# A change to a kernel

A Trainium2 kernel in raw Bass. Each change is traced through the code before it is run; then its result is given, and at the end why.

## The inputs

From the reference program:

~~~python
D_MODEL = 1024
BATCH = 1
SEQ = 256
DEPTH = 2
LRU_WIDTH = D_MODEL // 2
LRU_HEADS = 8
LRU_HEAD_DIM = LRU_WIDTH // LRU_HEADS
CONV_WIDTH = 4
LRU_C = 8.0
RWKV_WIDTH = D_MODEL // 2
RWKV_HEAD_DIM = 64
RWKV_HEADS = RWKV_WIDTH // RWKV_HEAD_DIM
DECAY_LORA = 64
AAA_LORA = 64
GATE_LORA = 128
RWKV_IN = 3 * RWKV_WIDTH + DECAY_LORA + AAA_LORA + GATE_LORA
EVEN_IN = 2 * LRU_WIDTH + RWKV_IN
GN_EPS = 64e-5
DIFF_HEAD_DIM = 64
DIFF_HEADS = D_MODEL // (2 * DIFF_HEAD_DIM)
DIFF_V_DIM = 2 * DIFF_HEAD_DIM
QKV_DIM = 2 * DIFF_HEADS * 2 * DIFF_HEAD_DIM + DIFF_HEADS * DIFF_V_DIM
ROPE_DIM = DIFF_HEAD_DIM // 4
ROPE_THETA = 500000.0
Q_BLOCK = 128
FFN_DIM = 2816
N_EXPERTS = 8
TOP_K = 2
EXPERT_DIM = 3584
RMS_EPS = 1e-6
F32 = jnp.float32
GRID_W = 64
CTX_LEN = 256
QBLK = 128
ROPE_THETA_2 = 10000.0
EPS = 1e-6
POOL_GROUPS = 4
POOL_CH = 64
POOL_DIM = POOL_GROUPS * POOL_CH
POOL_WINDOWS = (2, 4, 8, 16)
HEAD_DIM = 64
GQA_HEADS = 12
GQA_KV_HEADS = 4
MLA_HEADS = 8
MLA_V = 64
def setup_inputs(seed=0):
    out = dict(first_inputs(seed))
    for name, value in second_inputs(seed + 1).items():
        if name != "x":
            out[name + "_2"] = value
    return out
def setup_inputs(seed=0):
    import zlib
    import numpy as np
    out = dict(_drawn_inputs(seed))
    spreads = {}
    factors = {'e_gate_a_b': 8.0,
     'e_gate_x_b': 8.0,
     'e_k_k': 4.963,
     'e_k_a': 2.825,
     'e_gn_w': 3.714,
     'e_gn_b': 3.824,
     'o_k_norm': 3.162,
     'o_lambda_q1': 2.693,
     'o_subln': 3.998,
     'ctx_2': 3.295,
     'l0_ada_b_2': 4.057,
     'l0_norm_mix_2': 5.975,
     'l0_norm_ffn_2': 2.684,
     'l0_pool_scale_2': 5.824,
     'l0_q_gain_2': 8.0,
     'l0_k_gain_2': 8.0,
     'l1_ada_b_2': 4.533,
     'l1_norm_mix_2': 8.0,
     'l1_norm_ffn_2': 2.964,
     'l1_mla_q_a_gain_2': 8.0,
     'l1_mla_kv_a_gain_2': 8.0,
     'l1_mla_w_uq_2': 4.619,
     'l1_mla_q_gain_2': 8.0,
     'l1_mla_k_gain_2': 8.0,
     'l1_na_q_gain_2': 8.0,
     'l1_na_k_gain_2': 8.0,
     'l1_na_rpb_2': 40.765}
    for name, (base, spread) in spreads.items():
        noise = np.random.default_rng([zlib.crc32(name.encode()), seed]).standard_normal(out[name].shape)
        drawn = base * np.exp(spread * noise) if base else spread * noise
        out[name] = jnp.asarray(drawn.astype(out[name].dtype))
    for name, factor in factors.items():
        out[name] = (out[name] * factor).astype(out[name].dtype)
    return out
~~~

## The kernel

This version passes the check below. Parts that the changes do not touch are left out, as marked.

~~~python
import math
import numpy as np
import concourse.bass as bass
from concourse import mybir
from contextlib import ExitStack
P = 128
D = 1024
KD = D // P
T = 256
NT = T // P
F_FFN = 2816
N_EXP = 8
F_EXP = 3584
RING = 4
SLOT = 3 * D
FBLK = 128
NB_FFN = F_FFN // FBLK
# ... lines 18 to 26 left out
COLS = 384
# ... lines 28 to 77 left out
def program(nc, x_in, ctx_in, pos_in, pack_in, const_in, band_in, bias_in, stream_in, out):
# ... lines 79 to 83 left out
    ACT = mybir.ActivationFunctionType
    AX = mybir.AxisListType
    MUL, ADD, SUB, MAX, MIN = ALU.mult, ALU.add, ALU.subtract, ALU.max, ALU.min
    ctx = ExitStack()
# ... lines 88 to 96 stand in the diff
        geff = sb("geff", 2 * 2 * 2 * 8)
        small = sb("small", 768)
        ARENA = (nc.sbuf_usable_end - 16512) // 4 - (RING * SLOT + 2 * NT * D + N_PACK + N_CONST + 192 + 64 + 768) - 40
        with nc.sbuf_tensor("arena", [P, ARENA], f32) as arena:
            pass
        PARTS0 = 10240
        LOW = 6144
        r_low = sb("r_low", LOW, f32r)
        r_mid = sb("r_mid", PARTS0 - LOW, f32r)
        r_high = sb("r_high", 29696 - PARTS0, f32r)
        psum = ctx.enter_context(nc.psum_tensor("psum", [P, 8, 512], f32))
        sems = {}
        def sem(name):
            if name not in sems:
                sems[name] = ctx.enter_context(nc.semaphore(name))
            return sems[name]
        w_ready = [sem(f"w_ready{r}") for r in range(RING)]
        w_used = [sem(f"w_used{r}") for r in range(RING)]
# ... lines 115 to 120 left out
        def parts(o, n, spec, **kw):
            base, tile = (0, r_low) if o < LOW else (LOW, r_mid) if o < PARTS0 else (PARTS0, r_high)
            v = tile[:, o - base:o - base + n]
            return v.rearrange(spec, **kw)
# ... lines 125 to 134 left out
        slot_of = [ring[:, r * SLOT:(r + 1) * SLOT] for r in range(RING)]
# ... lines 136 to 141 left out
        O_XN, O_HT, O_W = 0, 2048, 6144
        xn = ar(O_XN, 2048, "p (j d) -> p j d", j=NT)
        hT = ar(O_HT, 4096, "p (k t) -> p k t", k=KD)
        counts = {}
        def step(eng, ins, name):
            ins.then_inc(sem(name), 1)
            counts[name] = counts.get(name, 0) + 1
            eng.wait_ge(sem(name), counts[name])
        def slot_ready(pe, n):
            pe.wait_ge(w_ready[n % RING], 16 * (n // RING + 1))
        def slot_used(eng, n):
            eng.wait_ge(w_used[n % RING], n // RING + 1)
# ... lines 154 to 194 left out
        def norm_dve(dve, k, src, gain, shift, off, meanwhile=None, summed=False, xn=xn, rstd_ctx=None, bank=0, rooted=False, shared=False):
# ... lines 196 to 201 left out
                step(dve, dve.tensor_copy(rstd_ctx, rstd[:, NT:2 * NT]), "dve_step")
# ... lines 203 to 206 left out
            for c in range(KD):
                if c % 2 == 0:
                    dve.wait_ge(sem("norm_tr"), 4 * k + c // 2 + 1)
# ... lines 210 to 214 left out
                if c == KD // 2 - 1:
                    ins.then_inc(sem("norm_half"), 1)
            step(dve, ins, "norm_hT")
            if shared:
                dve.sem_inc(sem("norm_half"), 1)
# ... lines 220 to 222 left out
        def rows_hi_act(act, k, gain, hi, name):
            for c in range(KD):
                if c % 2 == 0:
                    act.wait_ge(sem("norm_tr"), 4 * k + c // 2 + 1)
# ... lines 227 to 229 left out
        def rows_lo_dve(dve, src, gain, hi, lo, hi_name, hi0, lo_name, filler, rstd_ctx=None):
# ... lines 231 to 234 left out
                step(dve, dve.tensor_copy(rstd_ctx, rstd[:, NT:2 * NT]), "dve_step")
# ... lines 236 to 242 left out
            dve.sem_inc(sem("norm_half"), 1)
            dve.sem_inc(sem("norm_hT"), 1)
        def ctx_squares_dve(dve):
            dve.wait_ge(sem("ctx_in"), 32)
            for j in range(NT):
                step(dve, dve.tensor_tensor_reduce(xn[:, j, :], xc_tm[:, j, :], xc_tm[:, j, :], 1.0, 0.0, MUL, ADD,
                                                   ss[:, NT + j:NT + j + 1]), "dve_step")
# ... lines 250 to 252 left out
        def norm_pe(pe, k, xn=xn, bank=0):
            pe.wait_ge(sem("norm_xn"), k + 1)
            for c in range(KD):
# ... lines 256 to 258 left out
                if c % 2:
                    ins.then_inc(sem("norm_tr"), 1)
# ... lines 261 to 264 left out
        x_hi, x_lo = [parts(o, 2048, "p (k t) -> p k t", k=KD) for o in (0, 27648)]
# ... lines 266 to 290 left out
        def down_pe(pe, f, at, i, first, last, marks=False):
# ... lines 292 to 325 left out
        def split_act(act, f, at, i):
            r, turn, blk = at
            act.wait_ge(f["ready"][r], turn * 16 + 16)
# ... lines 329 to 333 left out
            act.activation(d_hi[:, i % 4, :], slot_of[r][:, 2 * D:3 * D], ACT.Copy).then_inc(sem(f["name"] + "_w_hi"), 1)
# ... lines 335 to 356 left out
        def split_dve(dve, f, at, i, first=0, end=3):
# ... lines 358 to 397 left out
        def ffn_pe(pe, q, name, spread=None):
            n0 = FIRST[name]
            pe.wait_ge(sem("x_lo"), q + 1)
            blocks_pe(pe, swiglu, n0 % RING, n0 // RING, q * NB_FFN, NB_FFN, spread)
        def ffn_act(act, k, q, name, gain=None):
# ... lines 403 to 406 left out
            else:
                act.wait_ge(sem("norm_tr"), 4 * k + 4)
# ... lines 409 to 415 left out
        def ffn_x_hi_act(act, f, cond, ready=None):
            for half in range(2):
                ks = slice(4 * half, 4 * half + 4)
                if ready:
                    act.wait_ge(sem(("norm_half", "norm_hT")[half]), ready)
                act.activation(f["x_hi"][:, ks, :], hT[:, ks, T * cond:T * cond + T], ACT.Copy).then_inc(sem("x_hi"), 1)
        def ffn_x_lo_dve(dve, f, q, cond):
            for half in range(2):
                ks = slice(4 * half, 4 * half + 4)
                dve.wait_ge(sem("x_hi"), 2 * q + half + 1)
                ins = dve.tensor_tensor(f["x_lo"][:, ks, :], hT[:, ks, T * cond:T * cond + T],
                                        f["x_hi"][:, ks, :].bitcast(f32), SUB)
            ins.then_inc(sem("x_lo"), 1)
# ... lines 429 to 435 left out
        def add_tokens(dve, q, dst, scale_row=None, tmp=None, name="rms_in"):
            for j in range(NT):
                for hf in range(2):
                    if 2 * j + hf < 2 * NT - 1:
                        out_tile_dve(dve)
                    else:
                        dve.wait_ge(sem("ffn_dn"), (q + 1) * NB_FFN)
                    add_half_dve(dve, dst, j, hf, 0, scale_row, tmp, name if hf or name != "rms_in" else "dve_step")
        def out_tile_pe(pe, n0, lhs, j, first, last):
            for hfs in ((0,), (1,)) if last else ((0, 1),):
                for k in range(KD):
                    n = n0 + k // 3
                    if first and k % 3 == 0:
                        slot_ready(pe, n)
                    w = slot_of[n % RING]
# ... lines 451 to 454 left out
                    if last and 1 in hfs and (k % 3 == 2 or k == KD - 1):
                        ins.then_inc(w_used[n % RING], 1)
                if 0 in hfs:
                    ins.then_inc(sem("out_tile"), 1)
# ... lines 459 to 465 stand in the diff
        def split_out(name, lhs, hi, lo, xh, xl, piece0):
            whi, wlo = [parts(o, 7 * D, "p (k n) -> p k n", k=7) for o in (hi, lo)]
            x_hi, x_lo = [parts(o, 2048, "p (k t) -> p k t", k=KD) for o in (xh, xl)]
            return {"n0": FIRST[name], "lhs": lhs, "hi": whi, "lo": wlo, "xh": x_hi, "xl": x_lo, "piece0": piece0}
        def out_weights(f, k):
            return slot_of[(f["n0"] + k // 3) % RING][:, (k % 3) * D:(k % 3) * D + D]
        def out_split_act(act, f, late=None):
            for s in OUT_STEPS:
# ... lines 474 to 477 left out
                else:
                    if s == 1 or s % 3 == 0:
                        slot_ready(act, f["n0"] + s // 3)
                    ins = act.activation(f["hi"][:, s - 1, :], out_weights(f, s), ACT.Copy)
                ins.then_inc(sem("piece_hi"), 1)
        def out_split_dve(dve, f, meanwhile):
            for i, s in enumerate(OUT_STEPS):
                dve.wait_ge(sem("piece_hi"), f["piece0"] + i + 1)
# ... lines 486 to 489 left out
                    ins = dve.tensor_tensor(f["lo"][:, s - 1, :], out_weights(f, s), f["hi"][:, s - 1, :].bitcast(f32), SUB)
                ins.then_inc(sem("piece_lo"), 1)
                if s == 3:
                    meanwhile()
        def out_split_pe(pe, f, spread=None):
# ... lines 495 to 503 left out
            for k in range(BY_BANK):
                if k == 0:
                    slot_ready(pe, f["n0"])
                else:
                    pe.wait_ge(sem("piece_lo"), f["piece0"] + OUT_STEPS.index(k) + 1)
# ... lines 509 to 511 left out
                if k % 3 == 2:
                    ins.then_inc(w_used[(f["n0"] + k // 3) % RING], 1)
                if k == 3 and spread:
                    spread()
            pe.wait_ge(sem("piece_lo"), f["piece0"] + N_OUT_STEPS)
            for j in range(NT):
                for hf in range(2):
                    for k in range(BY_BANK, KD):
                        ins = part(k, j, hf)
                        if k == 5 and j + 1 == NT and hf:
                            ins.then_inc(w_used[(f["n0"] + 1) % RING], 1)
                    if j + 1 == NT and hf:
                        ins.then_inc(w_used[(f["n0"] + 2) % RING], 1)
# ... lines 525 to 537 left out
                step(dve, dve.tensor_tensor(tmp[:, cols], src, scale_row[:, cols], MUL), "dve_step")
                src = tmp[:, cols]
            step(dve, dve.tensor_tensor(dst[:, j, cols], dst[:, j, cols], src, ADD), name)
        def add_tile_dve(dve, dst, j, src, scale_row=None, tmp=None):
            if scale_row is not None:
                step(dve, dve.tensor_tensor(tmp, src, scale_row, MUL), "dve_step")
                src = tmp
            step(dve, dve.tensor_tensor(dst[:, j, :], dst[:, j, :], src, ADD), "dve_step")
# ... lines 546 to 568 left out
        def ada_pe(pe, l, s0, s1):
# ... lines 570 to 573 left out
            for s in range(s0, s1):
# ... lines 575 to 582 left out
                ins.then_inc(w_used[n % RING], 1)
        def ada_rows_act(act, l, slots=ADA_SLOTS):
            slot_used(act, ada_slot(l, slots - 1))
            act.activation(ada_rows[l], psum[:, 6 + l, 0:COLS], ACT.Copy).then_inc(sem("ada_rows"), 1)
# ... lines 587 to 601 left out
                step(dve, dve.tensor_reduce(dst, parts_ps, AX.X, ADD), "dve_step")
            step(dve, dve.tensor_tensor(mod[l], mod[l], b, ADD), "dve_step")
# ... lines 604 to 608 left out
                    step(dve, dve.scalar_tensor_tensor(geff[:, o:o + 8], sc, 1.0, g, ADD, MUL), "dve_step")
        O_PJ, O_PS, O_YT, O_BON, O_GG, O_PR, O_BM, O_KM, O_MISC = 6144, 11864, 15448, 17496, 18520, 19544, 21592, 22616, 23640
        pj = ar(O_PJ, 22 * 260, "p (c t) -> p c t", c=22)
# ... lines 612 to 626 left out
        GVb, Ub = [ar(o, 1024, "p (j n) -> p j n", j=NT) for o in (12288, 13312)]
        WTb = ar(14336, 1024, "p (j c t) -> p j c t", j=NT, c=4)
        mask_c, level_c = ar(27648, 256), ar(27904, 384, "p (l t) -> p l t", l=6)
        eye_c = ar(28288, 64)
# ... lines 631 to 650 stand in the diff
                n = min(3, 22 - 3 * s)
                src = psum[:, 2 * (s % 2):2 * (s % 2) + 2, :].rearrange("p b n -> p (b n)")[:, 0:n * T]
                ins = act.activation(pj[:, 3 * s:3 * s + n, 4:260], src.rearrange("p (c t) -> p c t", c=n), ACT.Copy)
                if s == 2:
                    act.wait_ge(sem("rw_dve"), RW_COLS)
                for cc in range(n):
                    c = 3 * s + cc - 8
                    if c >= 0:
                        ins = act.activation(ps[:, c, :], src[:, cc * T:(cc + 1) * T], ACT.Copy, scale=omu[:, c:c + 1])
                ins.then_inc(sem("e_proj_ev"), 1)
# ... lines 661 to 682 left out
        def cols_dve(dve):
            def S(ins, name="dve_step"):
                step(dve, ins, name)
# ... lines 686 to 705 left out
            dve.wait_ge(sem("lru_act"), 1)
# ... lines 707 to 717 left out
            S(dve.tensor_scalar(spl, lacc, -8.0, None, MUL))
        N_LRU = 4
        u1, u2, u3, u4, u5, u6 = [ar(O_BON + 1024 * i, 1024, "p (c t) -> p c t", c=4) for i in range(6)]
        def lru_dve(dve):
# ... lines 722 to 751 stand in the diff
        def lru_pe(pe):
            pe.wait_ge(sem("lru_dve"), 2)
            for q, name in enumerate(("gate_a", "gate_x")):
                for c in range(4):
# ... lines 756 to 773 stand in the diff
            for c in range(c0, c1):
                step(dve, dve.scalar_tensor_tensor(ps[:, c, :], pj[:, 8 + c, 3:259], vec("e_shift_mu", c), ps[:, c, :],
                                                   MUL, ADD), name if c == c1 - 1 else "dve_step")
        def rwkv_keys_dve(dve):
# ... lines 778 to 783 left out
        def rwkv_in_dve(dve):
            def S(ins, name="dve_step"):
                step(dve, ins, name)
            r, k, v = ps[:, 0:4, :], ps[:, 4:8, :], ps[:, 8:12, :]
            dve.wait_ge(sem("e_proj_ev"), N_EIN)
# ... lines 789 to 1053 left out
            def S(ins, name="dve_step"):
                step(dve, ins, name)
# ... lines 1056 to 1083 left out
            def S(ins, name="dve_step"):
                step(dve, ins, name)
# ... lines 1086 to 1111 left out
        def rwkv_out_pe(pe):
# ... lines 1113 to 1118 left out
            def part(k, j):
# ... lines 1120 to 1126 left out
                if j == 1 and k in (2, 5, 7):
                    ins.then_inc(w_used[n % RING], 1)
# ... lines 1129 to 1143 left out
        def rwkv_out_dve(dve):
            def S(ins, name="dve_step"):
                step(dve, ins, name)
# ... lines 1147 to 1153 left out
            S(dve.reciprocal(t2[:, 0, :], t2[:, 0, :]), "rw_dve")
            dve.wait_ge(sem("head_sum"), VAR_SPREAD)
            S(dve.tensor_tensor(oT, oT, psum[:, 0:2, :].rearrange("p b (c t) -> p (b c) t", c=2), MUL))
            for c in range(4):
# ... lines 1158 to 1163 stand in the diff
            act.activation(t2[:, 0, :], t2[:, 0, :], ACT.Sqrt).then_inc(sem("rw_act"), 1)
        def split_proj(tag, name, widths, tiles, n, hi, lo, x, piece0, done, turn=0, mm0=0):
            ph, pl = [parts(o, n * KD // 2 * COLS, "p (b n) -> p b n", b=n) for o in (hi, lo)]
            return {"tag": tag, "n0": FIRST[name], "widths": widths, "tiles": tiles, "n": n, "hi": ph, "lo": pl, "x": x,
                    "turn": turn,
                    "pieces": 2 * len(widths), "piece0": piece0, "done": done, "mm0": mm0}
        def piece(f, i):
            half, r, w = i % 2, (f["n0"] + i // 2) % RING, KD // 2 * f["widths"][i // 2]
            return slot_of[r][:, half * w:half * w + w], f["hi"][:, i % f["n"], 0:w], f["lo"][:, i % f["n"], 0:w]
        def piece_act(act, f, i):
            src, hi, lo = piece(f, i)
            if i % 2 == 0:
                slot_ready(act, f["n0"] + i // 2)
            before = i - f["n"]
            if before >= 0 and before % 2 == 0:
                act.wait_ge(sem("piece_mm"), f["mm0"] + before // 2 + 1)
            elif before >= 0:
                slot_used(act, f["n0"] + before // 2)
            act.activation(hi, src, ACT.Copy).then_inc(sem("piece_hi"), 1)
        def piece_dve(dve, f, i):
            src, hi, lo = piece(f, i)
            dve.wait_ge(sem("piece_hi"), f["piece0"] + i + 1)
            dve.tensor_tensor(lo, src, hi.bitcast(f32), SUB).then_inc(sem("piece_lo"), 1)
# ... lines 1187 to 1208 left out
        def split_proj_pe(pe, f):
            for s, w in enumerate(f["widths"]):
                if s >= 2:
                    pe.wait_ge(sem(f["tag"] + "_ev"), s - 1)
                for half in range(2):
# ... lines 1214 to 1217 left out
                    pe.wait_ge(sem("piece_lo"), f["piece0"] + i + 1)
# ... lines 1219 to 1226 left out
                    ins.then_inc(w_used[(f["n0"] + s) % RING] if half else sem("piece_mm"), 1)
# ... lines 1228 to 1230 left out
            step(dve, dve.tensor_tensor(sq, v, v, MUL), "dve_step")
            step(dve, dve.tensor_reduce(ssq, sq, AX.X, ADD), "dve_step")
            rstd = inverse_root_dve(dve, ssq, width)
            step(dve, dve.tensor_tensor(v, v, rstd.unsqueeze(2).to_broadcast([P, groups, width]), MUL), "dve_step")
            if gain is not None:
                step(dve, dve.tensor_tensor(v, v, gain.unsqueeze(1).to_broadcast([P, groups, width]), MUL), "dve_step")
        def rope_dve(dve, x1, x2, cos, sin, tmp, shape):
            a, b = tmp
            step(dve, dve.tensor_tensor(a, x1, sin, MUL), "dve_step")
            step(dve, dve.tensor_tensor(b, x2, sin, MUL), "dve_step")
            step(dve, dve.tensor_tensor(x1, x1, cos, MUL), "dve_step")
            step(dve, dve.tensor_tensor(x2, x2, cos, MUL), "dve_step")
            step(dve, dve.tensor_tensor(x1, x1, b, SUB), "dve_step")
            step(dve, dve.tensor_tensor(x2, x2, a, ADD), "dve_step")
# ... lines 1245 to 1254 left out
        pos_i = sb("pos_i", NT, i32)
# ... lines 1256 to 1258 left out
        lam2, nlam = sm("lam2", 2), sm("nlam", 1)
        subg, subc = sm("subg", 128), sm("subc", 1)
        d_mx, d_rs, d_rc = sm("d_mx", 4), sm("d_rs", 4), sm("d_rc", 4)
        junk = sm("junk", 64)
# ... lines 1263 to 1271 stand in the diff
            S(dve.tensor_copy(posf, pos_i[:, :]))
            for j in range(NT):
                S(dve.tensor_scalar(rp_a[:, 8 * j:8 * j + 8], cst("freq"), posf[:, j:j + 1], None, MUL))
            magic = 1.5 * 2.0 ** 23
# ... lines 1276 to 1299 left out
        def diff_dve(dve):
            def S(ins, name="dve_step"):
                step(dve, ins, name)
# ... lines 1303 to 1305 left out
            for s in range(N_QKV):
                for i in next_pieces(qkv_split, s):
                    piece_dve(dve, qkv_split, i)
                if s in (2, 3, 5, 6):
# ... lines 1310 to 1317 left out
                    if j:
                        dve.sem_inc(sem("df_rope"), 1)
# ... lines 1320 to 1400 left out
        def diff_pe(pe):
            split_proj_pe(pe, qkv_split)
            for part in range(2):
                pe.wait_ge(sem("df_rope"), part + 1)
                pe.wait_ge(sem("qkv_ev"), N_QKV - 1 + part)
# ... lines 1406 to 1478 left out
        before = ar(8960, P)
# ... lines 1480 to 1490 left out
        which = ar(10144, 24, "p (n e) -> p n e", e=N_EXP)
# ... lines 1492 to 1517 left out
        def rows_hi(j, ks=slice(0, KD)):
# ... lines 1519 to 1545 left out
        def moe_transpose_pe(pe, at, p, chunks=(), ctx_parts=()):
# ... lines 1547 to 1573 left out
        def moe_pe(pe):
            pe.sem_inc(sem("moe_dn"), AHEAD)
            idle_pe(pe, 3, 5)
            pe.wait_ge(sem("norm_hT"), 4)
# ... lines 1578 to 1641 left out
        def moe_split_act(act, at, p, first=0, end=6, free=True):
# ... lines 1643 to 1657 left out
        def moe_stage_act(act, at, nxt, p, chunks=(), ctx_parts=(), out=None, xe_next=False):
# ... lines 1659 to 1684 left out
        def moe_act(act):
            for c in range(KD):
                if c % 4 < 2:
                    continue
                if c % 2 == 0:
                    act.wait_ge(sem("norm_tr"), 4 * 3 + c // 2 + 1)
# ... lines 1691 to 1703 left out
            def visit(v, more):
                for p in range(1, PAIRS):
# ... lines 1706 to 1708 left out
                    if not more and p == CTX_AT + KD:
                        act.activation(l0_x[1][0], hT[:, :, T:2 * T], ACT.Copy).then_inc(sem("l0_x_hi"), 1)
# ... lines 1711 to 1726 left out
        def moe_xe_dve(dve, v):
# ... lines 1728 to 1734 left out
            dve.tensor_tensor(xe_lo, xe, xe_hi.bitcast(f32), SUB).then_inc(sem("moe_xe"), 1)
        def moe_split_dve(dve, at, p, first=0, end=6):
# ... lines 1737 to 1747 left out
        def moe_stage_dve(dve, at, nxt, p, out=None, xe_next=None):
# ... lines 1749 to 1753 left out
            if xe_next is not None:
                dve.wait_ge(sem("moe_xe_hi"), xe_next + 2)
                dve.tensor_tensor(xe_lo, xe, xe_hi.bitcast(f32), SUB).then_inc(sem("moe_xe"), 1)
# ... lines 1757 to 1781 left out
            def S(ins, name="dve_step"):
                step(dve, ins, name)
# ... lines 1784 to 1817 left out
            def S(ins, name="dve_step"):
                step(dve, ins, name)
# ... lines 1820 to 1833 left out
            def S(ins, name="dve_step"):
                step(dve, ins, name)
# ... lines 1836 to 1845 left out
            def S(ins, name="dve_step"):
                step(dve, ins, name)
# ... lines 1848 to 1901 left out
        def spread_out_dve(dve, q, dst, bank=6):
            dve.wait_ge(sem("spread_ps"), q + 1)
            step(dve, dve.tensor_copy(dst, psum[:, bank:bank + 2, :].rearrange("p b n -> p (b n)")), "spread_ev")
        def spread_dve(dve, q, layer, idx, cond, dst, diag, bank=6):
# ... lines 1906 to 1916 left out
        def attn_pe(pe, units, probs, pT, ready=None):
            u0 = at_n["pe"]
            at_n["pe"] += len(units)
            def scores(n):
# ... lines 1921 to 1923 left out
                if ready and n == ready[0]:
                    pe.wait_ge(sem(ready[1]), ready[2])
# ... lines 1926 to 1995 left out
            def S(ins, name="dve_step"):
                step(dve, ins, name)
# ... lines 1998 to 2023 left out
        gdiag = ar(14336, 1024)
        gtmp = ar(22528, 1024)
        L0_ORDER = (1, 2, 3, 0)
# ... lines 2027 to 2033 stand in the diff
        l0_low = parts(2048, 4096, "p (k t) -> p k t", k=KD)
        l0_x = [(parts(o, 2048, "p (k t) -> p k t", k=KD), l0_low[:, :, T * g:T * g + T]) for g, o in ((0, 26624), (1, 0))]
        l0_xn = ar(24576, 2048, "p (j d) -> p j d", j=NT)
# ... lines 2037 to 2039 left out
        def l0_piece(i):
            half = i % 2
            return slot_of[l0_slot(i // 2) % RING][:, half * HALF:half * HALF + HALF], l0_hi[:, i % 4, :], l0_lo[:, i % 4, :]
        def l0_piece_act(act, i):
            src, hi, lo = l0_piece(i)
            if i % 2 == 0:
                slot_ready(act, l0_slot(i // 2))
            if i >= 4:
                slot_used(act, l0_slot((i - 4) // 2))
            act.activation(hi, src, ACT.Copy).then_inc(sem("piece_hi"), 1)
        def l0_piece_dve(dve, i):
            src, hi, lo = l0_piece(i)
            dve.wait_ge(sem("piece_hi"), L0_PIECE0 + i + 1)
            dve.tensor_tensor(lo, src, hi.bitcast(f32), SUB).then_inc(sem("piece_lo"), 1)
# ... lines 2054 to 2078 left out
        def l0_unit_pe(pe, u):
            q, cond = L0_UNITS[u]
            pe.wait_ge(sem("l0_x_lo"), 1 if cond else 3)
            if q >= 2:
                pe.wait_ge(sem("l0_ev"), L0_UNITS.index((q - 2, cond)) + 1)
            xh, xl = l0_x[cond]
            for half in range(2):
                i = 2 * q + half
                pe.wait_ge(sem("piece_lo"), L0_PIECE0 + i + 1)
# ... lines 2088 to 2098 left out
            else:
                ins.then_inc(w_used[l0_slot(q) % RING], 1)
# ... lines 2101 to 2164 left out
        def l0_act(act):
# ... lines 2166 to 2176 left out
            for half, ready in ((slice(0, 4), "norm_half"), (slice(4, 8), "norm_hT")):
                act.wait_ge(sem(ready), 5)
                act.activation(l0_x[0][0][:, half, :], hT[:, half, 0:T], ACT.Copy).then_inc(sem("l0_x_hi"), 1)
# ... lines 2180 to 2202 left out
        def l0_heads_dve(dve, q):
            def S(ins, name="dve_step"):
                step(dve, ins, name)
# ... lines 2206 to 2220 left out
            dve.sem_inc(sem("l0_heads"), 1)
        def l0_dve(dve):
            def S(ins, name="dve_step"):
                step(dve, ins, name)
# ... lines 2225 to 2266 left out
            dve.sem_inc(sem("x_sum"), 1)
# ... lines 2268 to 2304 left out
        def pair_pe(pe):
            pe.wait_ge(sem("x_lo"), 2)
            for i in range(N_PAIR):
                half = i // NB_FFN
                if i == NB_FFN:
                    pe.wait_ge(sem("x_lo"), 3)
# ... lines 2311 to 2330 left out
        def pair_act(act):
            split_act(act, swiglu, pair_at(0), 0)
            root_act(act, NT)
            act.wait_ge(sem("norm_tr"), 24)
# ... lines 2335 to 2337 left out
            for i in range(N_PAIR):
# ... lines 2339 to 2354 left out
                if i == CTX_TURN + KD:
                    act.wait_ge(sem("pair_ev"), 2 * KD)
                    act.activation(x_hi, ctx_fm, ACT.Copy).then_inc(sem("px_hi"), 1)
# ... lines 2358 to 2371 left out
        def pair_dve(dve):
            for i in range(N_PAIR):
                half = i // NB_FFN
                hidden_dve(dve, swiglu, pair_at(i), i)
                if i == NB_FFN:
                    dve.wait_ge(sem("ffn_dn"), 2 * NB_FFN)
                    for j in range(NT):
                        add_tile_dve(dve, xc_tm, j, psum[:, 2 * j:2 * j + 2, :].rearrange("p b n -> p (b n)"), fB, fp_tmp)
                    dve.sem_inc(sem("pair_sum"), 1)
# ... lines 2381 to 2389 left out
                if i == CTX_TURN + KD:
                    dve.wait_ge(sem("px_hi"), 3)
                    dve.tensor_tensor(x_lo, ctx_fm, x_hi.bitcast(f32), SUB).then_inc(sem("px_lo"), 1)
# ... lines 2393 to 2435 left out
        def l1_piece(i):
            s, half, b = L1_ORDER[i // 2], i % 2, i % 4 if i < 8 else i % 2
            w = KD // 2 * W_L1[s]
            src = slot_of[(n_l1 + s) % RING][:, half * w:half * w + w]
            return src, l1_hi[b // 2][:, b % 2, 0:w], l1_lo[b // 2][:, b % 2, 0:w]
        def l1_piece_act(act, i):
            src, hi, lo = l1_piece(i)
            if i % 2 == 0:
                slot_ready(act, n_l1 + L1_ORDER[i // 2])
            if i < 2:
                act.wait_ge(sem("ffn_gu"), 3 * NB_FFN)
                act.wait_ge(sem("ffn_dn"), 3 * NB_FFN - 2)
# ... lines 2448 to 2454 stand in the diff
        def l1_piece_dve(dve, i):
            src, hi, lo = l1_piece(i)
            dve.wait_ge(sem("piece_hi"), L1_PIECE0 + i + 1)
            dve.tensor_tensor(lo, src, hi.bitcast(f32), SUB).then_inc(sem("piece_lo"), 1)
        def l1_unit_pe(pe, u):
            s, cond, bank = L1_UNITS[u]
            w, i0 = W_L1[s], 2 * L1_ORDER.index(s)
            xh, xl = l1_x[cond]
            for half in range(2):
                i = i0 + half
                pe.wait_ge(sem("piece_lo"), L1_PIECE0 + i + 1)
                src, hi, lo = l1_piece(i)
                for j in range(NT):
                    dst = psum[:, bank + j, 0:w]
                    tk = slice(j * P, (j + 1) * P)
                    for k in range(KD // 2):
                        kk = half * (KD // 2) + k
                        kw = slice(k * w, (k + 1) * w)
# ... lines 2473 to 2475 left out
                if half == 0 and (s, cond) == (4, 0):
                    ins.then_inc(sem("piece_mm"), 1)
            ins.then_inc(sem("l1_mm") if cond else w_used[(n_l1 + s) % RING], 1)
# ... lines 2479 to 2492 left out
        def l1_kv_pe(pe, t):
# ... lines 2494 to 2501 left out
            if t == 3:
                pe.sem_inc(w_used[n % RING], 1)
# ... lines 2504 to 2510 left out
        def l1_q_pe(pe, j, bank):
# ... lines 2512 to 2518 left out
            if j:
                pe.sem_inc(w_used[n % RING], 1)
# ... lines 2521 to 2604 left out
        def l1_act(act):
# ... lines 2606 to 2616 left out
            for half, ready in ((slice(0, 4), "norm_half"), (slice(4, 8), "norm_hT")):
                act.wait_ge(sem(ready), 7)
                act.activation(l1_x[0][0][:, half, :], hT[:, half, 0:T], ACT.Copy).then_inc(sem("px_hi"), 1)
# ... lines 2620 to 2669 left out
            def S(ins, name="dve_step"):
                step(dve, ins, name)
# ... lines 2672 to 2678 left out
        def l1_dve(dve):
            def S(ins, name="dve_step"):
                step(dve, ins, name)
# ... lines 2682 to 2695 left out
            dve.wait_ge(sem("ffn_dn"), 3 * NB_FFN)
            for j in range(NT):
                add_tile_dve(dve, x_tm, j, psum[:, 2 * j:2 * j + 2, :].rearrange("p b n -> p (b n)"), fB, ftmp)
                dve.sem_inc(sem("x_sum"), 1)
# ... lines 2700 to 2702 left out
            for half in range(2):
                ks = slice(4 * half, 4 * half + 4)
# ... lines 2705 to 2712 left out
            dve.sem_inc(sem("l1_dve"), 1)
# ... lines 2714 to 2721 left out
            dve.sem_inc(sem("l1_dve"), 1)
# ... lines 2723 to 2736 left out
            dve.sem_inc(sem("l1_dve"), 1)
# ... lines 2738 to 2743 left out
            dve.sem_inc(sem("l1_dve"), 1)
            dve.wait_ge(sem("l1_ev"), 8)
            l1_rows_dve(dve, columns(0, C_NK, 8, 64), scratch(8, 64), 64, "l1_na_k_gain_2")
            dve.sem_inc(sem("l1_dve"), 1)
# ... lines 2748 to 2752 left out
        def _(sp):
            sp.dma_start(x[:, :], x_in).then_inc(sem("x_in"), 16)
            for dst, src, n in ((const, const_in, N_HEAD), (pack, pack_in, N_VEC)):
                sp.dma_start(dst[:, 0:n], src[:, 0:n]).then_inc(sem("head_in"), 16)
            for r in range(2):
                sp.dma_start(slot_of[r], stream_in[r]).then_inc(w_ready[r], 16)
            for dst, src, n, end in ((const, const_in, N_HEAD, N_CONST), (pack, pack_in, N_VEC, N_PACK)):
# ... lines 2760 to 2767 stand in the diff
                    sp.wait_ge(w_used[r], g)
                    sp.dma_start(slot_of[r], stream_in[g * RING + r]).then_inc(w_ready[r], 16)
            def load_steps(r, n):
                for b in range(2):
                    src = stream_in[n + b][:, 0:2 * D].rearrange("p (g e) -> p g e", g=2)
                    sp.dma_start(slot_of[r][:, b * 12 * P:(b + 1) * 12 * P].rearrange("p (g e) -> p g e", g=2),
                                 src[:, :, 0:6 * P]).then_inc(e_ready[r], 16)
            def load_rest(r, n):
                for b in range(2):
                    src = stream_in[n + b][:, 0:2 * D].rearrange("p (g e) -> p g e", g=2)
                    sp.dma_start(slot_of[r][:, b * 4 * P:(b + 1) * 4 * P].rearrange("p (g e) -> p g e", g=2),
                                 src[:, :, 6 * P:8 * P]).then_inc(e_ready[r], 16)
                for b in range(2):
                    sp.dma_start(slot_of[r][:, (1 + b) * D:(2 + b) * D], stream_in[n + b][:, 2 * D:3 * D])\
                      .then_inc(e_ready[r], 16)
            for r in (0, 2):
                sp.wait_ge(w_used[r], G_MOE)
                load_steps(r, MOE_SLOT0 + r)
                sp.wait_ge(w_used[r + 1], G_MOE)
                load_rest(r + 1, MOE_SLOT0 + r)
            with sp.Fori(1, (N_EXP - 1) * G_EXP) as g:
                for r in (0, 2):
                    sp.wait_ge(e_used[r], g)
                    load_steps(r, g * RING + (MOE_SLOT0 + r))
                    sp.wait_ge(e_used[r + 1], g)
                    load_rest(r + 1, g * RING + (MOE_SLOT0 + r))
            n_visits = moe_count(sp)
            sp.wait_ge(sem("moe_plan"), 2)
            with sp.Fori(N_EXP - 1, n_visits) as v:
                expert = sp.value_load(plan_i[0:1, bass.ds(v + 1, 1)], min_val=0, max_val=N_EXP - 1)
                with sp.Fori(0, G_EXP) as g:
                    for r in (0, 2):
                        sp.wait_ge(e_used[r], v * G_EXP + g)
                        load_steps(r, expert * NB_EXP + g * RING + (MOE_SLOT0 + r))
                        sp.wait_ge(e_used[r + 1], v * G_EXP + g)
                        load_rest(r + 1, expert * NB_EXP + g * RING + (MOE_SLOT0 + r))
            for r in range(RING):
                sp.wait_ge(e_used[r], n_visits * G_EXP)
                sp.dma_start(slot_of[r], stream_in[G_MOE * RING + r]).then_inc(w_ready[r], 16)
            n0 = FIRST["l1_in"]
            g0 = n0 // RING + 1
            with sp.Fori(G_MOE + 1, g0) as g:
                for r in range(RING):
                    sp.wait_ge(w_used[r], g)
                    sp.dma_start(slot_of[r], stream_in[g * RING + r]).then_inc(w_ready[r], 16)
            for n in [*range(g0 * RING, n0 + 4), n0 + 6, n0 + 7, n0 + 4, n0 + 5, *range(n0 + 8, (g0 + 2) * RING)]:
                sp.wait_ge(w_used[n % RING], n // RING)
                sp.dma_start(slot_of[n % RING], stream_in[n]).then_inc(w_ready[n % RING], 16)
            with sp.Fori(g0 + 2, g_end) as g:
                for r in range(RING):
                    sp.wait_ge(w_used[r], g)
                    sp.dma_start(slot_of[r], stream_in[g * RING + r]).then_inc(w_ready[r], 16)
            for b in range(2 * NT):
                sp.wait_ge(sem("x_final"), b + 1)
                sp.dma_start(out[:, 512 * b:512 * b + 512], x[:, 512 * b:512 * b + 512]).then_inc(sem("stored"), 16)
            sp.wait_ge(sem("stored"), 16 * 2 * NT)
# ... lines 2824 to 2852 left out
            norm_pe(pe, 7)
            idle_pe(pe, 7)
            gated_ffn_pe(pe, 5, 3, "l1_ffn")
        @block.scalar
# ... lines 2857 to 2871 stand in the diff
            squares_act(act)
            tokens_root_act(act, 2 * NT)
            ffn_act(act, 1, 0, "e_ffn", lambda c: vec("e_ln_ffn", c))
            squares_act(act)
# ... lines 2876 to 2884 left out
            tokens_root_act(act, NT)
            ffn_act(act, 7, 3, "l1_ffn")
        @block.vector
# ... lines 2888 to 2900 stand in the diff
            def ahead():
                ada_rows_dve(dve)
                first_split_dve(dve, "e_ffn", 0)
            rows_lo_dve(dve, x_tm, lambda c: vec("e_ln_ffn", c), x_hi, x_lo, "x_hi", 0, "x_lo", ahead, ctx_rstd)
            ffn_dve(dve, 0, "e_ffn", None, lambda: ada_mods_dve(dve, 0))
            add_tokens(dve, 0, x_tm)
            rows_lo_dve(dve, x_tm, lambda c: vec("o_ln_mix", c), x_hi, x_lo, "px_hi", 0, "px_lo",
                        lambda: first_pieces_dve(dve, qkv_split, 0, 1))
            dve.wait_ge(sem("ctx_in"), 32)
# ... lines 2910 to 2942 left out
        lo, hi = np.clip(tok - w // 2, 0, T), np.clip(tok - w // 2 + w, 0, T)
        src = np.arange(T)[:, None]
# ... lines 2945 to 2976 left out
        at = 0
# ... lines 2978 to 3050 left out
~~~

## The check

Each version is built for the chip and then run in the instruction-level simulator with its race detector on. The run must end, and the outputs must be finite and agree with the reference within bounds. A version can fail by a data race, a semaphore race, a deadlock, NaN or inf, wrong values, a read of memory that it has not written, or a refusal by the build. The simulator fills memory that was never written with NaN and refuses most reads of bytes that still belong to an earlier tile.

## Change 1, to the kernel above

~~~diff
--- before.py
+++ after.py
@@ -88,9 +88,13 @@
     with ctx:
         def sb(name, cols, dt=f32):
             return ctx.enter_context(nc.sbuf_tensor(name, [P, cols], dt))
-        ring = sb("ring", RING * SLOT)
+        with nc.sbuf_tensor("ring", [P, RING * SLOT], f32) as ring:
+            pass
+        r_ring = sb("r_ring", RING * SLOT, f32r)
         x = sb("x", NT * D)
-        xc = sb("xc", NT * D)
+        with nc.sbuf_tensor("xc", [P, NT * D], f32) as xc:
+            pass
+        r_xc = sb("r_xc", NT * D, f32r)
         pack = sb("pack", N_PACK)
         const = sb("const", N_CONST)
         mods = sb("mods", 2 * 48 * 2)
@@ -459,7 +463,7 @@
         def out_proj_pe(pe, n0, lhs, tiles):
             for t, j in enumerate(tiles):
                 out_tile_pe(pe, n0, lambda k: lhs[:, k, :], j, t == 0, t + 1 == len(tiles))
-        BY_BANK = 4
+        BY_BANK = 6
         OUT_STEPS = ("x0", 1, 2, "x1", 3, 4, 5, 6, 7)
         N_OUT_STEPS = len(OUT_STEPS)
         X_HALF = {"x0": slice(1, 4), "x1": slice(4, 8)}
@@ -631,20 +635,69 @@
         nrm = oT
         n_e = FIRST["e_in"]
         N_EIN = -(-EVEN_IN // COLS)
+        E_STEPS = [(s, k) for s in range(1, N_EIN) for k in range(KD)]
+        E_HOMES = [r_xc[:, COLS * i:COLS * (i + 1)] for i in range(5)] + \
+                  [r_high[:, o - PARTS0:o - PARTS0 + COLS] for o in (24936, 25320, 25704, 26088, 16472, 16856, 28352, 28736)]
+        N_HOMES = len(E_HOMES)
+        E_PIECES = 2 + len(E_STEPS)
+        ex_hi = parts(0, 2048, "p (k t) -> p k t", k=KD)
+        ex_lo = parts(2048, 4096, "p (k t) -> p k t", k=KD)[:, :, T:2 * T]
+        def e_step(i):
+            s, k = E_STEPS[i]
+            w, r = P * min(3, 22 - 3 * s), (n_e + s) % RING
+            at = slice(r * SLOT + k * COLS, r * SLOT + k * COLS + w)
+            return ring[:, at], E_HOMES[i % N_HOMES][:, 0:w], r_ring[:, at]
+        def e_x_act(act):
+            act.wait_ge(sem("norm_tr"), 4)
+            for half, ready in ((slice(0, 4), "norm_half"), (slice(4, 8), "norm_hT")):
+                act.wait_ge(sem(ready), 1)
+                act.activation(ex_hi[:, half, :], hT[:, half, 0:T], ACT.Copy).then_inc(sem("piece_hi"), 1)
+        def e_x_dve(dve):
+            for half in range(2):
+                ks = slice(4 * half, 4 * half + 4)
+                dve.wait_ge(sem("piece_hi"), half + 1)
+                dve.tensor_tensor(ex_lo[:, ks, :], hT[:, ks, 0:T], ex_hi[:, ks, :].bitcast(f32), SUB)\
+                   .then_inc(sem("piece_lo"), 1)
+        def e_steps_act(act, i0, i1):
+            for i in range(i0, i1):
+                src, hi, lo = e_step(i)
+                if E_STEPS[i][1] == 0:
+                    slot_ready(act, n_e + E_STEPS[i][0])
+                if i >= N_HOMES:
+                    act.wait_ge(sem("piece_mm"), i - N_HOMES + 1)
+                act.activation(hi, src, ACT.Copy).then_inc(sem("piece_hi"), 1)
+        def e_steps_dve(dve, i0, i1):
+            for i in range(i0, i1):
+                src, hi, lo = e_step(i)
+                dve.wait_ge(sem("piece_hi"), 2 + i + 1)
+                dve.tensor_tensor(lo, src, hi.bitcast(f32), SUB).then_inc(sem("piece_lo"), 1)
         def e_proj_pe(pe, s0, s1):
+            def dst(s, cc):
+                return psum[:, 2 * (s % 2) + cc // 2, (cc % 2) * T:(cc % 2) * T + T]
             if s0 == 0:
                 pe.wait_ge(sem("norm_hT"), 1)
-            for s in range(s0, s1):
-                slot_ready(pe, n_e + s)
+                slot_ready(pe, n_e)
+                w = slot_of[n_e % RING]
+                for cc in range(3):
+                    for k in range(KD):
+                        ins = pe.matmul(dst(0, cc), w[:, k * COLS + cc * P:k * COLS + (cc + 1) * P], hT[:, k, 0:T],
+                                        start=(k == 0), stop=(k == KD - 1))
+                ins.then_inc(w_used[n_e % RING], 1)
+            for s in range(max(s0, 1), s1):
                 if s >= 2:
                     pe.wait_ge(sem("e_proj_ev"), s - 1)
-                w = slot_of[(n_e + s) % RING]
-                for cc in range(min(3, 22 - 3 * s)):
-                    for k in range(KD):
-                        ins = pe.matmul(psum[:, 2 * (s % 2) + cc // 2, (cc % 2) * T:(cc % 2) * T + T],
-                                        w[:, k * COLS + cc * P:k * COLS + (cc + 1) * P], hT[:, k, 0:T],
-                                        start=(k == 0), stop=(k == KD - 1))
-                ins.then_inc(w_used[(n_e + s) % RING], 1)
+                n = min(3, 22 - 3 * s)
+                for k in range(KD):
+                    i = E_STEPS.index((s, k))
+                    src, hi, lo = e_step(i)
+                    pe.wait_ge(sem("piece_lo"), 2 + i + 1)
+                    for cc in range(n):
+                        at, end = slice(cc * P, (cc + 1) * P), k == KD - 1 and (cc == 1 or cc == n - 1)
+                        pe.matmul(dst(s, cc), lo[:, at], ex_hi[:, k, :], start=(k == 0 and cc != 1), stop=False)
+                        pe.matmul(dst(s, cc), hi[:, at], ex_hi[:, k, :], start=False, stop=False)
+                        ins = pe.matmul(dst(s, cc), hi[:, at], ex_lo[:, k, :], start=False, stop=end)
+                    ins.then_inc(sem("piece_mm"), 1)
+                pe.sem_inc(w_used[(n_e + s) % RING], 1)
         def e_proj_act(act, s0, s1):
             for s in range(s0, s1):
                 slot_used(act, n_e + s)
@@ -722,30 +775,42 @@
             def S(ins, name="dve_step"):
                 step(dve, ins, name)
             dve.wait_ge(sem("e_proj_ev"), 2)
+            e_steps_dve(dve, 16, 21)
             for c in range(4):
                 S(dve.tensor_scalar(u1[:, c, :], pj[:, c, 1:257], vec("e_conv_w", c), vec("e_conv_b", c), MUL, ADD))
             for n in range(1, 4):
                 for c in range(4):
                     S(dve.scalar_tensor_tensor(u1[:, c, :], pj[:, c, 1 + n:257 + n], vec("e_conv_w", 4 * n + c),
                                                u1[:, c, :], MUL, ADD), "lru_dve" if (n, c) == (3, 3) else "dve_step")
+            e_steps_dve(dve, 21, 37)
             dve.wait_ge(sem("lru_act"), 2)
             for c in range(4):
                 S(dve.tensor_scalar(u2[:, c, :], u2[:, c, :], spl[:, c:c + 1], None, MUL),
                   "lru_dve" if c == 3 else "dve_step")
+            e_steps_dve(dve, 37, 40)
             dve.wait_ge(sem("lru_act"), 3)
             S(dve.tensor_tensor(u6, u4, u4, MUL))
             S(dve.scalar_tensor_tensor(u6, u6, 1.0, u5, ADD, MUL))
             S(dve.tensor_scalar(u6, u6, -1.0, 0.0, MUL, MAX), "lru_dve")
+            e_steps_dve(dve, 40, 45)
             dve.wait_ge(sem("lru_act"), 4)
             S(dve.tensor_tensor(u5, u5, u3, MUL))
             S(dve.tensor_tensor(u5, u5, u1, MUL))
             for c in range(4):
                 S(dve.tensor_tensor_scan(yT[:, c, :], u4[:, c, :], u5[:, c, :], 0.0, MUL, ADD))
+            e_steps_dve(dve, 45, 56)
+        def lru_gelu_dve(dve):
+            def S(ins, name="dve_step"):
+                step(dve, ins, name)
             dve.wait_ge(sem("e_proj_ev"), 3)
             g = pj[:, 4:8, 4:260]
             S(dve.tensor_tensor(u1, g, g, MUL))
             S(dve.tensor_scalar(u1, u1, 0.044715, 1.0, MUL, ADD))
             S(dve.tensor_tensor(u1, u1, g, MUL), "lru_dve")
+        def lru_out_dve(dve):
+            def S(ins, name="dve_step"):
+                step(dve, ins, name)
+            g = pj[:, 4:8, 4:260]
             dve.wait_ge(sem("lru_act"), 5)
             S(dve.tensor_tensor(u2, u2, g, MUL))
             S(dve.tensor_tensor(yT[:, 0:4, :], yT[:, 0:4, :], u2, MUL))
@@ -756,18 +821,21 @@
                     ins = pe.matmul(psum[:, 4 + 2 * q + c // 2, (c % 2) * T:(c % 2) * T + T],
                                     mat(name)[:, c * P:(c + 1) * P], u1[:, c, :], start=True, stop=True)
             ins.then_inc(sem("lru_gates"), 1)
-        def lru_act(act):
+        def lru_gates_act(act):
             act.wait_ge(sem("lru_gates"), 1)
             for q, (t, b) in enumerate(((u2, "e_gate_a_b"), (u3, "e_gate_x_b"))):
                 for c in range(4):
                     ins = act.activation(t[:, c, :], psum[:, 4 + 2 * q + c // 2, (c % 2) * T:(c % 2) * T + T], ACT.Sigmoid,
                                          bias=vec(b, c))
             ins.then_inc(sem("lru_act"), 1)
+        def lru_exps_act(act):
             act.wait_ge(sem("lru_dve"), 3)
             act.activation(u4, u2, ACT.Exp)
             act.activation(u5, u2, ACT.Tanh).then_inc(sem("lru_act"), 1)
+        def lru_root_act(act):
             act.wait_ge(sem("lru_dve"), 4)
             act.activation(u5, u6, ACT.Sqrt).then_inc(sem("lru_act"), 1)
+        def lru_gelu_act(act):
             act.wait_ge(sem("lru_dve"), 5)
             act.activation(u2, u1, ACT.Sigmoid, scale=2.0 * math.sqrt(2.0 / math.pi)).then_inc(sem("lru_act"), 1)
         def shift_dve(dve, c0, c1, name):
@@ -1158,6 +1226,7 @@
                 S(dve.tensor_scalar(oT[:, c, :], oT[:, c, :], vec("e_gn_w", c), vec("e_gn_b", c), MUL, ADD))
             S(dve.tensor_tensor(oT, oT, bon, ADD))
             S(dve.tensor_tensor(yT[:, 4:8, :], oT, gg, MUL), "mix_fm")
+            ctx_squares_dve(dve)
             out_x_dve(dve, FIRST["e_out"], bank=2, halves=False)
         def rwkv_out_act(act):
             act.wait_ge(sem("rw_dve"), RW_VAR)
@@ -1263,9 +1332,10 @@
         ADA_1 = 13
         N_QKV = QKV // COLS
         qkv_split = split_proj("qkv", "qkv", [COLS] * N_QKV, [NT] * N_QKV, 4, 12288, 18432,
-                               lambda k, j: [x[:, k, j * P:(j + 1) * P] for x in (x_hi, x_lo)], 0, NB_FFN)
+                               lambda k, j: [x[:, k, j * P:(j + 1) * P] for x in (x_hi, x_lo)], E_PIECES, NB_FFN,
+                               mm0=len(E_STEPS))
         dsq0 = ar(24576, 1024)
-        o_split = split_out("o_out", hT, 10240, 17408, 6144, 8192, 2 * N_QKV)
+        o_split = split_out("o_out", hT, 10240, 17408, 6144, 8192, E_PIECES + 2 * N_QKV)
         def diff_cols_dve(dve):
             def S(ins, name="dve_step"):
                 step(dve, ins, name)
@@ -2027,7 +2097,7 @@
         L0_UNITS = ((0, 1), (1, 1), (0, 0), (1, 0), (2, 1), (2, 0), (3, 1), (3, 0))
         L0_HEADS = ((384, (("l0_q_gain_2", 6),)), (768, (("l0_q_gain_2", 4), ("l0_k_gain_2", 2))),
                     (1152, (("l0_k_gain_2", 2),)), (256, (("l0_q_gain_2", 2),)))
-        L0_PIECE0 = 2 * N_QKV + N_OUT_STEPS
+        L0_PIECE0 = E_PIECES + 2 * N_QKV + N_OUT_STEPS
         n_l0 = FIRST["l0_in"]
         HALF = KD // 2 * COLS
         l0_hi, l0_lo = [parts(o, 4 * HALF, "p (b n) -> p b n", b=4) for o in (12288, 18432)]
@@ -2448,7 +2518,7 @@
             elif i < 4:
                 act.wait_ge(sem("ffn_dn"), 3 * NB_FFN)
             elif i == 10:
-                act.wait_ge(sem("piece_mm"), N_QKV + 1)
+                act.wait_ge(sem("piece_mm"), len(E_STEPS) + N_QKV + 1)
             else:
                 slot_used(act, n_l1 + L1_ORDER[(i - 4) // 2 if i < 10 else 4])
             act.activation(hi, src, ACT.Copy).then_inc(sem("piece_hi"), 1)
@@ -2760,8 +2830,7 @@
                 sp.dma_start(dst[:, n:end], src[:, n:end]).then_inc(sem("pack_in"), 16)
             for r in range(2, RING):
                 sp.dma_start(slot_of[r], stream_in[r]).then_inc(w_ready[r], 16)
-            for dst, src in ((xc, ctx_in), (pos_i, pos_in)):
-                sp.dma_start(dst[:, :], src).then_inc(sem("ctx_in"), 16)
+            sp.dma_start(pos_i[:, :], pos_in).then_inc(sem("ctx_in"), 16)
             g_end = N_SLOTS_PADDED // RING
             with sp.Fori(1, min(G_MOE, g_end)) as g:
                 for r in range(RING):
@@ -2857,15 +2926,33 @@
         def _(act):
             ada_act(act)
             root_act(act, NT)
+            e_x_act(act)
+            e_steps_act(act, 0, 13)
             act.wait_ge(sem("lru_dve"), 1)
             act.activation(lexp, lz, ACT.Exp, scale=-1.0).then_inc(sem("lru_act"), 1)
-            e_proj_act(act, 0, N_LRU)
-            lru_act(act)
-            e_proj_act(act, N_LRU, 6)
+            e_proj_act(act, 0, 1)
+            e_steps_act(act, 13, 16)
+            e_proj_act(act, 1, 2)
+            e_steps_act(act, 16, 24)
+            e_proj_act(act, 2, 3)
+            e_steps_act(act, 24, 32)
+            e_proj_act(act, 3, N_LRU)
+            e_steps_act(act, 32, 37)
+            lru_gates_act(act)
+            e_steps_act(act, 37, 40)
+            lru_exps_act(act)
+            e_proj_act(act, N_LRU, 5)
+            e_steps_act(act, 40, 45)
+            lru_root_act(act)
+            e_steps_act(act, 45, 48)
+            e_proj_act(act, 5, 6)
+            e_steps_act(act, 48, 56)
             rwkv_keys_act(act)
             e_proj_act(act, 6, 7)
             rwkv_norm_act(act)
             e_proj_act(act, 7, N_EIN)
+            act.dma_start(xc[:, :], ctx_in).then_inc(sem("ctx_in"), 16)
+            lru_gelu_act(act)
             rwkv_in_act(act)
             rwkv_act(act)
             rwkv_out_act(act)
@@ -2888,13 +2975,18 @@
         def _(dve):
             dve.wait_ge(sem("x_in"), 16)
             norm_dve(dve, 0, x_tm, lambda c: vec("e_ln_mix", c), None, 0, lambda: dve.wait_ge(sem("head_in"), 32))
+            e_x_dve(dve)
+            e_steps_dve(dve, 0, 8)
             dve.wait_ge(sem("ada_silu"), 1)
             ada_z_dve(dve, 0)
+            e_steps_dve(dve, 8, 13)
             cols_dve(dve)
             step(dve, dve.memset(pj[:, :, 0:4], 0.0), "dve_step")
+            e_steps_dve(dve, 13, 16)
             lru_dve(dve)
-            ctx_squares_dve(dve)
             rwkv_keys_dve(dve)
+            lru_gelu_dve(dve)
+            lru_out_dve(dve)
             rwkv_in_dve(dve)
             rwkv_dve(dve)
             rwkv_out_dve(dve)
~~~

### Trace

1. The hunks, in diff order.
- `ring` and `xc` become freed f32 tensors, with `r_ring` and `r_xc` (f32r) taking their bytes.
- `BY_BANK` goes from 4 to 6.
- New `E_STEPS`, `E_HOMES`, `e_x_*` and `e_steps_*`. `e_proj_pe` becomes a three-product split for s >= 1, using `piece_hi`, `piece_lo`, `piece_mm` and PSUM banks 0 to 3.
- `lru_dve` is interleaved with split steps. The gelu part moves to `lru_gelu_dve` and `lru_out_dve`, and `lru_act` is cut into four.
- `ctx_squares_dve` moves into `rwkv_out_dve`.
- `piece0`, `mm0`, `L0_PIECE0` and the `piece_mm` wait of `l1_piece_act` gain offsets.
- The `xc` load moves from SP to ACT. The ACT and DVE bodies are reordered.

2. Allocation. `with nc.sbuf_tensor("ring", ...) as ring: pass` followed by `sb("r_ring", RING * SLOT, f32r)` is the form already used for `arena` and `r_low`/`r_mid`/`r_high`. Both new tensors are exactly as large as the ones they overlay, so the total does not grow.

3. Sizes. EVEN_IN = 1024 + 1792 = 2816, so `N_EIN` = 8, `E_STEPS` has 56 entries and `E_PIECES` = 58. There are 5 + 8 = 13 homes.
- The xc homes end at 1920 <= 2048. The last high home ends at 29120 <= 29696.
- Homes 16472 to 17240 lie in `yT[:, 4:8]` (16472 to 17496). Printed writes there begin only at `yT[:, 4:8, :], oT, gg`; the scan writes `yT[:, c]` for c < 4.
- Homes from 28352 begin where `eye_c` ends (28288 + 64).
- The homes at 24936 to 26472 lie above O_MISC, whose contents are left out.

4. The x pieces. `ex_hi` covers 0 to 2048, the bytes of `xn`. Could ACT overwrite `xn` before the transposes read it? `act.wait_ge(sem("norm_tr"), 4)` covers all four pairs. `ex_lo` is columns T to 2T of each k, while step 0 reads `hT[:, k, 0:T]`, so they are disjoint. The first split matmul waits `piece_lo` >= 3, which follows both x pieces on DVE.

5. Split operands. ACT writes hi, DVE waits `piece_hi` >= 2 + i + 1 and writes lo over the weights in the ring under `r_ring`. PE waits `piece_lo` >= 2 + i + 1.
- At i = 0 both thresholds are 3; at i = 30, 33; at i = 55, 58.
- Home reuse: i = 13 waits `piece_mm` >= 1, i = 55 waits >= 43, i.e. step 42, the previous user of home 3. The increment is on the last matmul of the step. hi and lo have f32r destinations, so both operands of every split matmul are f32r.

6. PSUM flags. For s = 1, banks 2 and 3: cc = 0 and cc = 1 share bank 2. Would cc = 1 accumulate on stale data, having `start=False`? At k = 0 the first write to the bank is cc = 0 with start. By the Trainium skill's PSUM page that clears the written bits of the whole bank, so cc = 1 overwrites and then adds. No second start follows in that bank, so cc = 0 keeps its partial sum. cc = 2 starts its own bank. For s = 7, n = 1 and cc = 0 both starts and stops. The bank's final product carries the stop.

7. Cross-engine progress, in step numbers.
- ACT does 0 to 12 before waiting `lru_dve` >= 1. DVE does 0 to 12 before `cols_dve`, so this closes.
- ACT 13 to 15 need `piece_mm` 1 to 3, from s = 1. ACT 16 to 23 need up to 11, steps 8 to 10, already split by DVE.
- ACT 24 to 31 need up to 19, i.e. steps 16 to 18. DVE does 16 to 20 after `e_proj_ev` >= 2, given earlier by ACT.
- `e_proj_act(3, N_LRU)` needs step 23. DVE reaches 21 to 23 after the convolution, with hi 23 already made.
- ACT 32 to 36 need 24, all of s = 3. Then the gates need `lru_dve` >= 2, posted before DVE's 21 to 36.
- ACT 37 to 39 need 25 to 27 from s = 4, and DVE has split those. `lru_exps_act` needs `lru_dve` 3, posted before DVE waits for hi 37.
- ACT 40 to 44 need up to 32, within s = 4. `lru_root_act` needs `lru_dve` 4, posted before DVE's 40 to 44.
- ACT 45 to 47 need 33 to 35 in s = 5. ACT 48 to 55 need 36 to 43, so steps 40 to 42 of s = 6 must run before `rwkv_keys_act`.

8. Could PE put a key product that waits on `rwkv_keys_dve` ahead of s = 6? Then ACT at i = 53 (needs 41) and DVE would stop. PE's order is in left-out lines, which the change does not touch. The printed code shows no such placement, and this stays a residual risk.

9. The moved gelu. DVE waits `lru_act` >= 5 in `lru_out_dve`, while ACT first runs `rwkv_norm_act` and `e_proj_act(7, N_EIN)`. Could `rwkv_norm_act` need `rwkv_in_dve`, now behind that wait? In the old order `rwkv_in_dve` had `e_proj_ev` >= N_EIN before its main work, and that value came only after `rwkv_norm_act`. So it cannot depend on work after that wait.
`u1` and `u2` are now written again after `rwkv_keys_dve`. They span 17496 to 19544, the O_BON and O_GG addresses, named like bonus and gate. The key body is left out, so its writes are not judged.

10. `pe.sem_inc(w_used[...], 1)` follows the last matmul instead of being attached to it. It releases the slot to SP, the PSUM banks to ACT, and after s = 7 the xc bytes. Step 55 uses home 55 % 13 = 3, which is in `r_xc`. The Trainium skill's PSUM page warns that an increment on a sequencer nop can fire before an earlier matmul ends. Whether `sem_inc` is such an instruction or waits for the engine is not printed. `l1_kv_pe` and `l1_q_pe` release slots with `pe.sem_inc` too, but the lines before it are left out. This remains open as a possible race on the last matmul.

11. The ctx load. `act.dma_start(xc[:, :], ctx_in)` follows the slot_used wait for s = 7, so earlier home reads are ordered before it, apart from the tail in step 10. Two DMAs still add 16 each to `ctx_in`, and printed waits ask for 32, met only by both. `ctx_squares_dve` writes `xn` after `rwkv_in_dve` waited for `e_proj_ev` 8, so `ex_hi` is dead.

12. `BY_BANK` = 6. The first loop posts `w_used` at k = 2 and k = 5. In the second, k is 6 and 7, so `if k == 5` never fires; the third slot posts at the end. One post per slot. `OUT_STEPS.index(5)` is 6, so PE waits for 7 pieces, and by then ACT and DVE have read all of slot 1. `spread()` still comes after k = 3, before DVE's later pieces are needed.

13. Offsets. qkv starts at 58, o_split at 58 + 16, L0 at 58 + 16 + 9. qkv waits `piece_mm` from 56, and l1 waits 56 + 8 + 1 = 65, matching 56 plus 8 qkv plus one l1 post. `L1_PIECE0` is left out; the diff leaves it alone, consistent with a definition built on `L0_PIECE0`.

14. Weighing. Counts, homes, flags and printed wait cycles close. The riskiest new access is the ctx load over `r_xc`, ordered by the slot_used wait of `e_proj_act(7, N_EIN)` through `pe.sem_inc`. A race there ranks first among the residual faults; a PE-order deadlock and an overlap in unprinted scratch come next. No printed line proves a fault, so a pass is the forecast.

Verdict before the run: it passes the check (chance of passing: 69 in 100).

### Result

The version failed with a data race.

~~~text
RaceCondition: Single-core race (core 0)
WRITE(ring) without proper synchronization with prior op READ(r_ring) which is PE instruction #45, but this WRITE is only synchronized with PE instructions through #44. The current op is SDMA packets on HWDGE queue of SP (qSPDynamicHW) engines 0,1,2,3,4,5,6,7,8,9,10,11,12,13,14,15 (#11 on engine 0).
Prior Instruction I-484 :  PE Matmult wait:S[piece_lo]>=3 out=[dt.float32@psum_set+1024:[[4096, 128], [1, 256]]] in=[dt.float32r@r_low_set:[[6144, 128], [1, 256]], dt.float32r@r_ring_set+3072:[[12288, 128], [1, 128]]] start_tensor_calc=True stop_tensor_calc=False tile_size=(128, 128) tile_position=(0, 0) 
Current Instruction I-82 :  SP DMACopy out=[dt.float32@ring_set+3072:[[12288, 128], [1, 3072]], R64[SP_bcreg0_lo:SP_bcreg0_hi]] in=[dt.float32@stream_dram_set:R[SP_tmp_80][[3072, 128], [1, 3072]], R64[SP_bcreg0_lo:SP_bcreg0_hi]] queue=qSPDynamicHW mode=Copy oob_is_err=True cce_op=AluOpType.bypass single_packet=False ant_dge_precooked=True  update:S[w_ready1]+=16
~~~

## Trying a fix

Step 10 found it: `pe.sem_inc(w_used[(n_e + s) % RING], 1)` does not wait for the matmuls before it, so SP's write to `ring`+3072 covers PE only through #44, while #45 (I-484, `piece_lo`>=3) reads `r_ring`+3072. PE must await its own `piece_mm` first.

~~~diff
--- before.py
+++ after.py
@@ -698,4 +698,5 @@
                         ins = pe.matmul(dst(s, cc), hi[:, at], ex_lo[:, k, :], start=False, stop=end)
                     ins.then_inc(sem("piece_mm"), 1)
+                pe.wait_ge(sem("piece_mm"), i + 1)
                 pe.sem_inc(w_used[(n_e + s) % RING], 1)
         def e_proj_act(act, s0, s1):
~~~

After k = 7, `i + 1` equals 8s, the number of `piece_mm` posts so far, and the last is attached to the final matmul. The release then covers all reads of the slot, the PSUM writes and the `r_xc` homes. The wait needs only PE's own matmuls, so it closes no cycle, and no count moves. The main remaining risk is a second fault in scratch shared with left-out lines, such as `u1` and the homes above O_MISC. Chance of passing: 76 in 100.

The patched version passed the check.

The run confirms that awaiting PE's own `piece_mm` before the bare `sem_inc` orders the slot's matmuls; the patched version was not run on a chip. It cures the fault and keeps the whole change, but PE now drains after each slot from s = 1 before it goes on to the next, an overlap given up. The old code attached `w_used` to the slot's last matmul; in the new loop that matmul already carries the `piece_mm` increment. The scratch overlaps that the forecast feared did not show.

## Why change 1 failed

The Trainium skill's PSUM page decides the case: semaphore ops are sequencer-only, and the sequencer waits for earlier engine instructions to be dispatched, not to complete. The old loop was protected by `ins.then_inc(w_used[(n_e + s) % RING], 1)` on its last matmul, since matmuls complete in program order. A chip is exposed too: weights, or PSUM banks that `slot_used` lets ACT read, can be taken too early (not run).

The trace in hindsight. Step 10 quoted the deciding line and the page's warning, then stopped at "Whether `sem_inc` is such an instruction or waits for the engine is not printed." The page names sem ops beside nop as sequencer-only, so the doubt was answerable, and the old `ins.then_inc(w_used...)` in the diff showed what had been removed.

The step also limited the risk to "the last matmul". By itself a bare increment covers no matmul: I-484 in the message is the first split product of s = 1, not the last.

Step 11 took the same shortcut: the `slot_used` wait does not order "earlier home reads". The printed `piece_mm` waits on ACT reach 43, i.e. steps 0 to 42; steps 52 to 55 in `r_xc` stay unproven before the ctx load. In the patched version PE waits for `piece_mm` to reach 56 before it releases the last slot, which orders them. The same step's reason that `ex_hi` is dead, `e_proj_ev` 8, failed likewise: ACT posts that value after the same `slot_used` wait, so it did not show that the s = 7 matmuls had read `ex_hi`. Step 14 ranked that load first although SP's refill of slot 1 comes much earlier.

To carry over. When a change replaces an increment attached to an engine instruction, such as a matmul, by a standalone `sem_inc` on the same queue, treat that increment as ordering none of the earlier instructions whose completion the queue has not already waited for, and check every buffer and PSUM bank that its waiters then reuse or read.
